# A change to a kernel

A Trainium2 kernel in Tile. Each change is traced through the code before it is run; then its result is given, and at the end why.

## The inputs

From the reference program:

~~~python
D_MODEL = 1024
BATCH = 1
SEQ = 1024
DEPTH = 1
DEC_BATCH = 1
DEC_SEQ = 32
PAST_LEN = 256
CHUNK = 64
GLA_HEADS = 4
GLA_DK = 64
GLA_DV = 128
GLA_LR = 16
GLA_GATE_TAU = 16.0
GDN_HEADS = 4
GDN_DK = 128
GDN_DV = 128
CONV_W = 4
GLA_QK = GLA_HEADS * GLA_DK
GLA_V = GLA_HEADS * GLA_DV
GDN_QK = GDN_HEADS * GDN_DK
GDN_V = GDN_HEADS * GDN_DV
GDN_QKV = 2 * GDN_QK + GDN_V
D_MIX = GLA_V + GDN_V
IN_SIZES = (GLA_QK, GLA_QK, GLA_V, GLA_LR, GLA_V, GDN_QKV, GDN_HEADS, GDN_HEADS, GDN_V)
N_IN = GLA_QK * 2 + GLA_V * 2 + GLA_LR + GDN_QKV + 2 * GDN_HEADS + GDN_V
PEER_HEADS = 8
PEER_QDIM = 256
PEER_HALF = PEER_QDIM // 2
N_KEYS = 128
N_EXPERTS = N_KEYS * N_KEYS
PEER_TOPK = 16
PEER_BLOCK = 256
NORM_EPS = 1e-6
kernel_name = "hymba_gla_gdn_peer_stream_step"
_drawn_inputs = setup_inputs
def setup_inputs(seed: int = 0) -> dict:
    key = jax.random.key(seed)
    ks = jax.random.split(key, 24)
    f32 = jnp.float32
    nrm = lambda k, shape, scale: jax.random.normal(k, shape, f32) * scale
    dt = jnp.exp(jax.random.uniform(ks[12], (DEPTH, GDN_HEADS), f32, math.log(1e-3), math.log(1e-1)))
    return {
        "x_prompt": nrm(ks[0], (BATCH, SEQ, D_MODEL), 1.0),
        "x_sample": nrm(ks[1], (DEC_BATCH, DEC_SEQ, D_MODEL), 1.0),
        "state_gla": nrm(ks[2], (DEPTH, DEC_BATCH, GLA_HEADS, GLA_DK, GLA_DV), 0.1),
        "state_gdn": nrm(ks[3], (DEPTH, DEC_BATCH, GDN_HEADS, GDN_DK, GDN_DV), 0.1),
        "state_gdn_conv": nrm(ks[4], (DEPTH, DEC_BATCH, CONV_W - 1, GDN_QKV), 1.0),
        "norm_mix_w": 1.0 + nrm(ks[5], (DEPTH, D_MODEL), 0.02),
        "w_in": nrm(ks[6], (DEPTH, D_MODEL, N_IN), D_MODEL ** -0.5),
        "gla_w_gk2": nrm(ks[7], (DEPTH, GLA_LR, GLA_QK), GLA_LR ** -0.5),
        "gla_b_gk": nrm(ks[8], (DEPTH, GLA_QK), 0.1),
        "gla_norm_w": 1.0 + nrm(ks[9], (DEPTH, GLA_DV), 0.02),
        "gdn_conv_w": nrm(ks[10], (DEPTH, CONV_W, GDN_QKV), CONV_W ** -0.5),
        "gdn_a_log": jnp.log(jax.random.uniform(ks[11], (DEPTH, GDN_HEADS), f32, 1.0, 16.0)),
        "gdn_dt_bias": jnp.log(jnp.expm1(dt)),
        "gdn_norm_w": 1.0 + nrm(ks[13], (DEPTH, GDN_DV), 0.02),
        "w_out": nrm(ks[14], (DEPTH, D_MIX, D_MODEL), D_MIX ** -0.5),
        "norm_ffn_w": 1.0 + nrm(ks[15], (DEPTH, D_MODEL), 0.02),
        "peer_wq": nrm(ks[16], (DEPTH, D_MODEL, PEER_HEADS * PEER_QDIM), D_MODEL ** -0.5),
        "peer_k1": nrm(ks[17], (DEPTH, PEER_HEADS, N_KEYS, PEER_HALF), PEER_HALF ** -0.5),
        "peer_k2": nrm(ks[18], (DEPTH, PEER_HEADS, N_KEYS, PEER_HALF), PEER_HALF ** -0.5),
        "peer_u": nrm(ks[19], (DEPTH, N_EXPERTS, D_MODEL), D_MODEL ** -0.5),
        "peer_v": nrm(ks[20], (DEPTH, N_EXPERTS, D_MODEL), D_MODEL ** -0.5),
        "norm_final_w": 1.0 + nrm(ks[21], (D_MODEL,), 0.02),
    }
def setup_inputs(seed=0):
    import zlib
    import numpy as np
    out = dict(_drawn_inputs(seed))
    spreads = {}
    factors = {'gla_norm_w': 6.87,
     'gdn_norm_w': 7.304,
     'norm_ffn_w': 8.0,
     'peer_wq': 4.343,
     'peer_k1': 4.385,
     'peer_k2': 4.439,
     'peer_u': 4.698,
     'peer_v': 4.214,
     'norm_final_w': 2.745}
    for name, (base, spread) in spreads.items():
        noise = np.random.default_rng([zlib.crc32(name.encode()), seed]).standard_normal(out[name].shape)
        drawn = base * np.exp(spread * noise) if base else spread * noise
        out[name] = __import__('jax').numpy.asarray(drawn.astype(out[name].dtype))
    for name, factor in factors.items():
        out[name] = (out[name] * factor).astype(out[name].dtype)
    return out
~~~

## The kernel

This version passes the check below. Parts that the changes do not touch are left out, as marked.

~~~python
from contextlib import ExitStack, nullcontext
from itertools import chain
import numpy as np
import concourse.bass as bass
import concourse.tile as tile
from concourse import mybir
from concourse._compat import with_exitstack
from concourse.masks import make_identity
F32 = mybir.dt.float32
F32R = mybir.dt.float32r
I32 = mybir.dt.int32
U8 = mybir.dt.uint8
U16 = mybir.dt.uint16
BF16 = mybir.dt.bfloat16
AF = mybir.ActivationFunctionType
ALU = mybir.AluOpType
AX = mybir.AxisListType
P = 128
D = 1024
KB = D // P
SEQ = 1024
DEC = 32
NT = SEQ // P
EPS = 1e-6
NEG = -3.0e38
TOPK = 16
NCAND = 50
LENS = [16, 8, 5, 4, 3, 2, 2, 2]
OFFS = [0, 16, 24, 29, 33, 36, 38, 40, 42, 43, 44, 45, 46, 47, 48, 49]
PROJ = [[0, 1, "S"], [2, 3, 4], [5, 6, 7]]
GROUPS = [[0], [1, "S"], [2, 3], [4, 5], [6, 7]]
DENSE = [3, 4, 5, 6, "S"]
HALVES = [9, 8]
CB = 4
OB = 2
SB = {"s_w2k_128": 9, "s_w1k_256": 4, "s_w1k_64": 6, "s_qh": 2}
COMING = {1: [0, 1], 2: [2, 3]}
CP = 2
BGN = [0, 0, 14, 14, 14, 14, 14, 14, 14]
GORD = [3, "S", 4, 5, 6]
GN = 3
WB = 2
UB = 3
VB = 5
NG = NT + 1 - len(DENSE)
WDB = 3
EARLY = [0, 1, 2]
SP0 = 2
W2 = 10
TM = 4
GT = 32
def bc(ap, shape):
    return ap.to_broadcast(shape)
@with_exitstack
def layer_kernel(ctx: ExitStack, tc: tile.TileContext, A: dict):
    nc = tc.nc
    mm = nc.tensor.matmul
    const = ctx.enter_context(tc.tile_pool(name="const", bufs=1))
    dram = ctx.enter_context(tc.tile_pool(name="dram", bufs=1, space=bass.MemoryType.DRAM))
    psum = ctx.enter_context(tc.tile_pool(name="psum", bufs=1, space=bass.MemoryType.PSUM))
    gs = ctx.enter_context(tc.tile_pool(name="gs", bufs=1, side="right"))
    rctx = ExitStack()
    rt = rctx.enter_context(tc.tile_pool(name="rt", bufs=1))
    mctx = ExitStack()
    mc = mctx.enter_context(tc.tile_pool(name="mc", bufs=1))
    mx = mctx.enter_context(tc.tile_pool(name="mx", bufs=1))
    nbank = [0]
    def bank(name, stream=None):
        if stream is None:
            nbank[0] += 1
            stream = ("rt", "gla", "rt", "gla", "gdA", "gdB")[nbank[0] % 6]
        return psum.tile([P, 512], F32, name=name, tag=stream, bufs=1 if stream in ("gdA", "gdB") else 2)
    def mixer_tables():
        tc.keep_in_program_order(nc.scalar.preload_act_table_set("natural_log_exp_and_others"))
    mixer_tables()
    ident = const.tile([P, P], F32, name="ident")
    make_identity(nc, ident)
    ones = const.tile([P, P], F32, name="ones")
    nc.gpsimd.memset(ones, 1.0)
    eps = const.tile([P, 1], F32, name="eps")
    nc.vector.memset(eps, EPS)
    tri = mc.tile([P, P], F32, name="tri")
    nc.gpsimd.memset(tri, 1.0)
    nc.gpsimd.affine_select(out=tri, in_=tri, pattern=[[1, P]], base=0, channel_multiplier=-1,
                            compare_op=ALU.is_ge, fill=0.0)
    stc = mc.tile([P, P], F32, name="stc")
    nc.gpsimd.memset(stc, 1.0)
    nc.gpsimd.affine_select(out=stc, in_=stc, pattern=[[-1, P]], base=-1, channel_multiplier=1,
                            compare_op=ALU.is_ge, fill=0.0)
    iota128 = const.tile([P, P], F32, name="iota128")
    nc.gpsimd.iota(iota128, pattern=[[1, P]], base=0, channel_multiplier=0,
                   allow_small_or_imprecise_dtypes=True)
    offs = const.tile([P, 15], F32, name="offs")
    for q in range(15):
        nc.gpsimd.memset(offs[:, q:q + 1], float(OFFS[q + 1]))
    noffs = const.tile([P, 15], F32, name="noffs")
    nc.vector.tensor_scalar(noffs, offs, -1.0, 1.0, op0=ALU.mult, op1=ALU.add)
    def row_bcast(name, src, n, pool):
        t = pool.tile([P, n], F32, name=name)
        nc.sync.dma_start(t, bass.AP(tensor=src.tensor, offset=src.offset, ap=[[0, P], [1, n]]))
        return t
    def ntok(t):
        return DEC if t == "S" else P
    xres, h2d, xdram = {}, {}, {}
    MD = sum(ntok(t) for t in DENSE)
    dcol = {t: i * P for i, t in enumerate(DENSE)}
    h2Td = dram.tile([P, KB, MD], F32, name="h2Td")
    where, d_sm, d_qk, d_cv, d_tm = {}, [], [], [], []
    for g, ts in enumerate(PROJ):
        for i, t in enumerate(ts):
            where[t] = g, i
        n = i * P + ntok(t)
        d_sm.append(dram.tile([64, n], F32, name=f"d_sm{g}"))
        d_qk.append(dram.tile([P, 4, n], F32, name=f"d_qk{g}"))
        d_cv.append(dram.tile([P, 12, n], F32, name=f"d_cv{g}"))
        d_tm.append(dram.tile([3, n, 512], F32, name=f"d_tm{g}"))
    gd = dram.tile([P, P // CB, MD // GT, CB * GT], F32, name="gd")
    def rms_scale(x, n, pool):
        ss = pool.tile([P, 1], F32, name="rs_ss", bufs=3)
        if pool.name == "rt":
            junk = rt.tile([P, D], BF16, name="rs_junk", tag="T")
        elif pool.name == "dv":
            junk = dn.tile([P, D], BF16, name="rs_junk", tag="w", bufs=3)
        else:
            junk = gp.tile([P, D], F32, name="rs_junk", tag="vg", bufs=VB)
        nc.scalar.activation(junk[:n], x, AF.Square, accum_out=ss[:n])
        return inverse_rms(ss, n, pool)
    def inverse_rms(ss, n, pool):
        r = pool.tile([P, 1], F32, name="rs_r", bufs=3)
        nc.scalar.activation(r[:n], ss[:n], AF.Ln, bias=eps[:n], scale=1.0 / D)
        nc.scalar.activation(r[:n], r[:n], AF.Exp, scale=-0.5)
        return r
    def transpose_rows(dst, off, src, n, halves=(0, 1), stream=None):
        for half in halves:
            p = bank("ptr", stream)
            for j in range(4):
                b = (half * 4 + j if len(halves) == 2 else j) * P
                nc.tensor.transpose(p[:, j * P:j * P + n], src[:n, b:b + P],
                                    ident[:n, :n])
            nc.scalar.copy(dst[:, half * 4:half * 4 + 4, off:off + n],
                           p.rearrange("p (j t) -> p j t", j=4)[:, :, :n])
    def col(t):
        return SEQ if t == "S" else t * P
    def split(hi, lo, x):
        nc.scalar.copy(hi, x)
        nc.vector.tensor_tensor(lo, x, hi.bitcast(F32), op=ALU.subtract)
        return hi, lo
    def mm3(out, a, b, first, last, **kw):
        mm(out, a[0], b[0], start=first, stop=False, **kw)
        mm(out, a[1], b[0], start=False, stop=False, **kw)
        mm(out, a[0], b[1], start=False, stop=last, **kw)
    aA, egA, nrA = [], [], []
    for g, ts in enumerate(PROJ):
        aA.append(mc.tile([P, len(ts), 4], F32, name=f"aA{g}"))
        egA.append(mc.tile([P, len(ts), 12], F32, name=f"egA{g}"))
        nrA.append(mc.tile([P, len(ts), 20], F32, name=f"nrA{g}"))
    def pieces(g):
        ts = PROJ[g]
        nf = sum(t != "S" for t in ts)
        return [(0, nf, P)] + [(nf, nf + 1, DEC)] * (nf < len(ts))
    def frame_gates(g, p1, smT, dtb, nexa):
        ni = len(PROJ[g])
        a, eg = aA[g], egA[g]
        sm = p1.tile([P, ni, 8], F32, name="sm")
# ... lines 165 to 167 left out
        for i0, i1, n in pieces(g):
# ... lines 169 to 173 left out
        x = p1.tile(S3, F32, name="gx")
        nc.vector.tensor_tensor(x, sm[:, :, 0:4], bc(dtb[:, None, :], S3), op=ALU.add)
        e = p1.tile(S3, F32, name="ge")
        nc.vector.scalar_tensor_tensor(e, x, -1.0, x, op0=ALU.mult, op1=ALU.min)
        nc.scalar.activation(e, e, AF.Exp)
        ib = p1.tile(S3, F32, name="ib")
# ... lines 180 to 193 left out
    def frame_norms(g, p1, ss, ib):
        ni = len(PROJ[g])
        nr = nrA[g]
        for i0, i1, n in pieces(g):
            nc.vector.tensor_scalar(ss[:n, i0:i1], ss[:n, i0:i1], EPS, None, op0=ALU.add)
        ln = p1.tile([P, ni, 8], F32, name="lnn")
# ... lines 200 to 208 left out
    def project(g):
        tiles = PROJ[g]
        ni = len(tiles)
        N = (ni - 1) * P + ntok(tiles[-1])
        first, last = g == 0, g == len(PROJ) - 1
        sample = tiles[-1] == "S"
        streams = ("pv", "pv", "gla", "gla", "rt", "gdA", "gdB") if first else ("pv",)
        turn = [0]
        def pbank(name):
            turn[0] += 1
            return bank(name, streams[turn[0] % len(streams)])
        xin = []
        for t in tiles:
            x = rt.tile([P, D], F32, name="x", tag="xr", bufs=2)
            nc.sync.dma_start(x[:ntok(t)], A["xs"] if t == "S" else A["xp"][t * P:(t + 1) * P, :])
            xin.append(x)
            if t == tiles[0]:
                nmix = rt.tile([P, D], F32, name="nmix", tag="wqb", bufs=4)
                nc.sync.dma_start(nmix, bass.AP(tensor=A["nmix"].tensor, offset=A["nmix"].offset, ap=[[0, P], [1, D]]))
        hh = p1.tile([P, KB, 3 * P], F32R, name="hh")
        hl = p1.tile([P, KB, 3 * P], F32R, name="hl")
        def chunk(src):
            w = rt.tile(list(src.shape), F32, name="w", tag="wqb", bufs=4)
            nc.sync.dma_start(w, src)
            wh = p1.tile(list(src.shape), F32R, name="wh", tag="wh", bufs=WB)
            wl = p1.tile(list(src.shape), F32R, name="wl", tag="wl", bufs=WB)
            return split(wh, wl, w)
        for i, t in enumerate(tiles):
            n, x = ntok(t), xin[i]
            ss = p1.tile([P, 1], F32, name="ss", bufs=2)
            junk = rt.tile([P, D], BF16, name="rs_junk", tag="T")
# ... lines 240 to 252 left out
        def by_channel(src):
            p = pbank("pcm")
            for kh in range(2):
                w = chunk(src[kh])
                for a, b in ((w[0], hh), (w[0], hl), (w[1], hh)):
                    for k in range(4):
                        mm(p[:, :N], a[:, k], b[:, kh * 4 + k, :N], start=b is hh and a is w[0] and kh + k == 0,
                           stop=a is w[1] and kh * 4 + k == KB - 1)
            return p
        def row_tile():
            return p1.tile([P, 3 * P], F32, name="row", bufs=2)
        if first:
            cw = pk["cw"] = p1.tile([P, 12, 4], F32, name="cw")
            nc.sync.dma_start(cw, A["convw"])
            pk["gw"] = p1.tile([P, 2, P], F32, name="gw")
# ... lines 268 to 270 left out
            pk["hist"] = p1.tile([P, 12, 3], F32, name="hist")
            nc.vector.memset(pk["hist"], 0.0)
            pk["tails"] = p1.tile([P, 12, 3], F32, name="tails")
# ... lines 274 to 285 left out
        ss = p1.tile([P, ni, 8], F32, name="ssn")
# ... lines 287 to 289 left out
        def norms():
            b, sq = sqs.pop(0)
            pn = bank("pn", "rt")
            for i, t in enumerate(tiles):
                n, o = ntok(t), i * P + (3 if t == "S" else 0)
                mm(pn[:n, i:i + 1], sq[:, o:o + n], ones[:, 0:1], start=True, stop=True)
            for i0, i1, n in pieces(g):
                nc.scalar.copy(ss[:n, i0:i1, b], pn[:n, i0:i1])
            if b == 7:
                frame_norms(g, p1, ss, ib)
        for u in range(16):
# ... lines 301 to 311 left out
            L = N + 3 if sample else N
            ci = p1.tile([P, 3 * P + 3], F32, name="ci", bufs=1)
# ... lines 314 to 327 left out
            if b < 8:
                sq = p1.tile([P, 3 * P], F32, name="sq", bufs=1)
# ... lines 330 to 335 left out
        for u in range(6):
# ... lines 337 to 351 left out
            for i, t in enumerate(tiles):
                n = ntok(t)
                o = p1.tile([P, 256], F32, name="o", bufs=OB)
# ... lines 355 to 369 left out
    def inputs(t):
        n = ntok(t)
        g, c0 = where[t][0], where[t][1] * P
        sml = mtile(t, [64, n], "sml", bufs=2)
        nc.sync.dma_start(sml, d_sm[g][:, c0:c0 + n])
        nc.vector.memset(sml[32:33], 1.0)
        qk = mtile(t, [P, 4, n], "qk", bufs=2)
        nc.sync.dma_start(qk, d_qk[g][:, :, c0:c0 + n])
        cv = mtile(t, [P, 12, n], "cv", bufs=2)
        nc.sync.dma_start(cv, d_cv[g][:, :, c0:c0 + n])
        mixT[t] = rt.tile([P, KB, n], F32, name="mixT", tag="mixS" if t == "S" else "mixT", bufs=1 if t == "S" else 3)
        return gdn_free(t, cv), gla(t, qk, sml[:33])
    def by_token(t, c):
        n = ntok(t)
        g, c0 = where[t][0], where[t][1] * P
        x = mx.tile([P, 512], F32, name=f"tm{c}", tag="tm", bufs=TM)
        nc.sync.dma_start(x[:n], d_tm[g][c, c0:c0 + n, :])
        return x
    def mtile(t, shape, name, tag=None, bufs=1):
        if t != "S":
            return mx.tile(shape, F32, name=name, tag=tag or name, bufs=bufs)
        tag = "s_" + (f"{tag}_{int(np.prod(shape[1:]))}" if tag in ("w1k", "w2k") else name)
        return sp.tile(shape, F32, name=name, tag=tag, bufs=SB.get(tag, 1))
    def out_proj(tiles):
        for t in tiles:
            xres[t] = rt.tile([P, D], F32, name="xr", bufs=2)
            nc.sync.dma_start(xres[t][:ntok(t)], A["xs"] if t == "S" else A["xp"][t * P:(t + 1) * P, :])
        for half in range(8):
            w = rt.tile([P, KB, P], F32, name="wch", tag="wqb", bufs=4)
# ... lines 399 to 407 left out
        for t in tiles:
            n = ntok(t)
            xdram[t] = dram.tile([n, D], F32, name=f"xd_{t}")
            nc.sync.dma_start(xdram[t], xres[t][:n])
    def route(tiles):
        offs = {}
        N = 0
# ... lines 415 to 417 left out
        h2T = rt.tile([P, KB, N], F32, name="h2T", bufs=1)
        nffn = rt.tile([P, D], F32, name="nffn", tag="wqb", bufs=4)
        nc.sync.dma_start(nffn, bass.AP(tensor=A["nffn"].tensor, offset=A["nffn"].offset, ap=[[0, P], [1, D]]))
        for t in tiles:
# ... lines 422 to 428 left out
            else:
                h2d[t] = dram.tile([n, D], F32, name=f"h2d_{t}")
                nc.sync.dma_start(h2d[t], h2[:n])
        vt = {t: rt.tile([P, 16, 16], F32, name="vt", bufs=2) for t in tiles}
        it = {t: rt.tile([P, 16, 16], U16, name="it", bufs=2) for t in tiles}
        for b in range(16):
            w = rt.tile([P, KB + 1, P], F32, name="wqb", tag="wqb", bufs=4)
# ... lines 436 to 439 left out
            qb = rt.tile([P, N], F32, name="qb", bufs=2)
# ... lines 441 to 445 left out
            for i, t in enumerate(tiles):
                n = ntok(t)
                sc = rt.tile([P, P], F32, name="sc", bufs=2)
                nc.scalar.copy(sc[:n], ps[:n, i * P:(i + 1) * P])
                sc2 = rt.tile([P, P], F32, name="sc2", bufs=2)
# ... lines 451 to 461 left out
    def routing(tiles):
        yield from out_proj(tiles)
        yield from route(tiles)
    def gla(t, qk, glrT):
# ... lines 466 to 468 left out
        if t == "S":
            S = mtile(t, [P, 2, P], "s1_S", tag="w1k", bufs=8)
            nc.sync.dma_start(S, A["sgla"].rearrange("(c two) d e -> (two d) c e", two=2))
        else:
            S = S1["P"]
# ... lines 474 to 485 left out
        G = mtile(t, [P, 2, n], "G", tag="w1k", bufs=8)
# ... lines 487 to 502 left out
        for lv in range(-1, n.bit_length() - 1):
            if lv < 0:
                qh, kh = qk[:, 0:2], qk[:, 2:4]
            else:
                s = 1 << lv
                E = mtile(t, [P, 2, n], "E", tag="w1k", bufs=8)
# ... lines 509 to 542 left out
        mix = head_norm(n, oh, None, g1, sp.tile([P, 512], F32, name="s_mix") if t == "S" else None)
        yield None
        pS = bank("pgs", st)
# ... lines 546 to 555 left out
    def head_norm(n, o, rq, gate, mix=None):
        which = "A" if rq is None else "B"
        if mix is None:
            mix = mx.tile([P, 512], F32, name="mix")
        ss = mx.tile([P, 4], F32, name="hn_ss" + which, bufs=1)
        junk = mx.tile([P, P], F32, name="hn_junk" + which)
# ... lines 562 to 574 left out
    def gdn_free(t, cv):
# ... lines 576 to 593 left out
        LT = mtile(t, [P, 4, n], "LT", tag="w2k", bufs=W2)
# ... lines 595 to 601 left out
        QK = mtile(t, [P, 4, n], "QK", tag="w2k", bufs=W2)
        nc.vector.tensor_tensor(QK[:n], pq[:n, :4 * n].rearrange("p (h t) -> p h t", h=4), dec[:n], op=ALU.mult)
        def v3(p):
            return p[:n, :4 * n].rearrange("p (h t) -> p h t", h=4)
        X = mtile(t, [P, 4, n], "X", tag="w2k", bufs=W2)
        XT = mtile(t, [P, 4, n], "XT", tag="w2k", bufs=W2)
        idb = bc(ident[:n, None, :n], [n, 4, n])
        nlv = n.bit_length() - 1
        for lv in range(nlv):
            if lv == 0:
                ML = mtile(t, [P, 4, n], "ML", tag="w2k", bufs=W2)
# ... lines 613 to 625 left out
            nc.vector.tensor_tensor(T1[:n], v3(p1), bc(lmt[:n, lv, None, :n], [n, 4, n]), op=ALU.mult)
            def blk(x, half):
                return x.rearrange("p (b x) -> p b x", x=2 * s)[:, :, half * s:(half + 1) * s]
            def upd(x, p, half):
                xv = x[:n].rearrange("p h (b x) -> p (h b) x", x=2 * s)[:, :, half * s:(half + 1) * s]
                nc.vector.tensor_tensor(xv, xv, p[:n, :2 * n].rearrange("p (c x) -> p c x", x=s), op=ALU.subtract)
# ... lines 632 to 645 left out
    def gdn_state(t):
        n = ntok(t)
        if t == "S":
            S = mx.tile([P, 4, P], F32, name="s2_S", tag="w2k", bufs=W2)
            nc.sync.dma_start(S, A["sgdn"].rearrange("h d e -> d h e"))
        else:
            S = S2["P"]
# ... lines 653 to 659 left out
        kt = mx.tile(H4, F32, name="kt", tag="w2k", bufs=W2)
# ... lines 661 to 665 left out
        vy = mx.tile(H4, F32, name="vy", tag="w2k", bufs=W2)
# ... lines 667 to 677 left out
        py = bank("py", "gdB")
        for h in range(4):
            mm(py[:n, h * P:(h + 1) * P], XT[:n, h, :], ry[:n, h, :], start=True, stop=True)
        z = mx.tile(H4, F32, name="z", tag="w2k", bufs=W2)
        nc.vector.tensor_tensor(z[:n], py[:n].rearrange("p (h d) -> p h d", h=4), bc(nbr2[:n, :, None], [n, 4, P]),
                                op=ALU.mult)
        zd = mx.tile(H4, F32, name="zd", tag="w2k", bufs=W2)
# ... lines 685 to 689 left out
        o = mx.tile([P, 512], F32, name="od", tag="w2k", bufs=W2)
# ... lines 691 to 711 left out
    def select(t, vt, it, h0=0, h1=8):
        n, H = ntok(t), h1 - h0
        hs = slice(h0, h1)
        v4 = vt.rearrange("p (h two) k -> p h two k", two=2)[:n, hs]
        i4 = it.rearrange("p (h two) k -> p h two k", two=2)[:n, hs]
        ca = rt.tile([P, 8, NCAND], F32, name="ca")
# ... lines 718 to 722 left out
        scv = rt.tile([P, 8, 16], F32, name="scv")
        pos = rt.tile([P, 8, 16], U16, name="pos")
        yield None
        for h in range(H):
            ca2 = rt.tile([P, NCAND], F32, name="ca2", bufs=2)
# ... lines 728 to 735 left out
        posf = rt.tile([P, 8, 16], F32, name="posf")[:n, :H]
        nc.vector.tensor_copy(posf, pos[:n, :H])
        S3 = [n, H, 16]
        M = rt.tile([P, 15, P], U8, name="M")[:n, :, :H * 16]
# ... lines 740 to 743 left out
        if h0 == 0:
            pool = rt if t in DENSE else gs
            picked[t] = [rt.tile([P, P], U16, name="i1", bufs=len(DENSE)), rt.tile([P, P], U16, name="i2", bufs=len(DENSE)),
                         pool.tile([P, P], F32, name="gate", bufs=len(DENSE) if t in DENSE else NG)]
        i1, i2, g3 = [x.rearrange("p (h k) -> p h k", h=8)[:n, hs] for x in picked[t][:3]]
        nc.scalar.copy(i1, bc(i4[:, :, 0, 0:1], S3))
        base = rt.tile([P, 8, 16], F32, name="base")[:n, :H]
# ... lines 751 to 758 left out
        q2 = rt.tile([P, 8, 16], U16, name="q2")[:n, :H]
        nc.vector.scalar_tensor_tensor(q2, posf, float(OFFS[8]), base, op0=ALU.is_lt, op1=ALU.mult)
        T = rt.tile([P, 8, 16, 8], U16, name="T")[:n, :H]
        nc.scalar.copy(T, bc(i4[:, :, 1, None, 0:8], [n, H, 16, 8]))
        for w in (8, 4, 2, 1):
            bit = rt.tile([P, 8, 16], U16, name="bit", bufs=2)[:n, :H]
            nc.vector.tensor_scalar(bit, q2, w, None, op0=ALU.bitwise_and)
            nc.vector.copy_predicated(T[:, :, :, 0:w], bc(bit[:, :, :, None], [n, H, 16, w]),
                                      bc(i4[:, :, 1, None, 8:16], [n, H, 16, 8]) if w == 8 else T[:, :, :, w:2 * w])
        nc.scalar.copy(i2, T[:, :, :, 0])
        if t not in DENSE:
            row_numbers(t, hs)
        yield None
        nc.vector.tensor_tensor(g3, sc, bc(sc[:, :, 0:1], S3), op=ALU.subtract)
        nc.scalar.activation(g3, g3, AF.Exp)
        gsum = rt.tile([P, 8], F32, name="gsum")[:n, :H]
        nc.vector.tensor_reduce(out=gsum, in_=g3, axis=AX.X, op=ALU.add)
        nc.vector.reciprocal(gsum, gsum)
        nc.vector.tensor_tensor(g3, g3, bc(gsum[:, :, None], S3), op=ALU.mult)
        yield None
        if h1 == 8:
            sel[t] = picked[t] if t in DENSE else prepare_rows(t)
    def selecting(wait=False):
        while chosen or (wait and running[0]):
            if chosen:
                yield from select(*chosen.pop(0))
            else:
                yield None
    def mark_end():
        running[0] = False
        yield None
    def gate_matrix(t):
        i1, i2, gate = sel[t]
        n = ntok(t)
        ff = gx.tile([P, 2, P], F32, name="ff")
        nc.scalar.copy(ff[:n, 0, :], i1[:n])
        nc.scalar.copy(ff[:n, 1, :], i2[:n])
        p = bank("pgt", "gla")
        for i, x in enumerate((ff[:n, 0, :], ff[:n, 1, :], gate[:n])):
            nc.tensor.transpose(p[:, i * n:(i + 1) * n], x, ident[:n, :n])
        fw = gx.tile([P, 3, P], F32, name="gmf")
        nc.scalar.copy(fw[:, :, :n], p[:, :3 * n].rearrange("p (a t) -> p a t", a=3))
        f1, f2, gT = [fw[:, i, :] for i in range(3)]
        for ch in range(n // GT):
            st = gx.tile([P, P, GT], F32, name="gst", bufs=2)
            for q in range(GT // 4):
                t0 = ch * GT + q * 4
                Aq = gx.tile([P, 4, P], F32, name="gA", tag="gab", bufs=6)
                Bq = gx.tile([P, 4, P], F32, name="gB", tag="gab", bufs=6)
                nc.vector.tensor_tensor(Bq, bc(iota128[:, None, :], [P, 4, P]), bc(f2[:, t0:t0 + 4, None], [P, 4, P]),
                                        op=ALU.is_equal)
                nc.vector.tensor_tensor(Aq, bc(iota128[:, None, :], [P, 4, P]), bc(f1[:, t0:t0 + 4, None], [P, 4, P]),
                                        op=ALU.is_equal)
                for j in range(4):
                    nc.scalar.activation(Aq[:, j, :], Aq[:, j, :], AF.Copy, scale=gT[:, t0 + j:t0 + j + 1])
                pm = bank("pgm", ("gla", "gdA", "gla", "gdB")[q % 4])
                for j in range(4):
                    mm(pm[:, j * P:(j + 1) * P], Aq[:, j, :], Bq[:, j, :], start=True, stop=True)
                nc.scalar.copy(st[:, :, q * 4:q * 4 + 4].rearrange("p i t -> p t i"),
                               pm.rearrange("p (t i) -> p t i", t=4))
                yield None
            nc.sync.dma_start(gd[:, :, dcol[t] // GT + ch, :], st.rearrange("p (g c) t -> p g (c t)", c=CB))
    def dense_in():
        M = MD
        hl = dn.tile([P, KB, M], F32R, name="hl")
        hh = dn.tile([P, KB, M], F32R, name="hh")
        hp = []
        for kb in range(KB):
            hx = dn.tile([P, M], F32, name="hx", tag="w", bufs=3)
            nc.sync.dma_start(hx, h2Td[:, kb, :])
            hp.append(split(hh[:, kb, :], hl[:, kb, :], hx))
        return hp
    def dense(hp):
        M = MD
        MF = M - DEC
        DQ = D // 4
        whole = DENSE[:-1]
        pS = bank("pS", "gdB")
        vrows = A["v"].rearrange("(a b) d -> b a d", b=P)
        for j in range(P // CB):
            G = dv.tile([P, M // GT, CB, GT], F32, name="G", bufs=2)
            if j > 0:
                nc.sync.dma_start(G, gd[:, j].rearrange("p c (b f) -> p c b f", b=CB))
            ws, vs = [], []
            for b in range(CB):
                blk = j * CB + b
                ux = dv.tile([P, KB, P], F32, name="ux", tag="vx", bufs=4)
                (nc.scalar if blk < 1 else nc.sync).dma_start(ux, A["ut"][blk])
                uh = dv.tile([P, KB, P], F32R, name="uh", bufs=2)
                ul = dv.tile([P, KB, P], F32R, name="ul", bufs=2)
                with tc.high_priority() if blk < 1 else nullcontext():
                    u = split(uh, ul, ux)
                w = dn.tile([P, M], F32, name="w", bufs=3)
                f = 0
                for nf in HALVES:
                    cs = slice(f * GT, (f + nf) * GT)
                    f += nf
                    pD = bank("pD", "rt")
                    for kb in range(KB):
                        mm3(pD[:, :nf * GT], (u[0][:, kb, :], u[1][:, kb, :]), [x[:, cs] for x in hp[kb]],
                            kb == 0, kb == KB - 1)
                    nc.scalar.activation(w[:, cs], pD[:, :nf * GT], AF.Gelu_apprx_tanh)
                if blk == P - 1:
                    mixer_tables()
                if j == 0 and b == 0:
                    nc.sync.dma_start(G, gd[:, j].rearrange("p c (b f) -> p c b f", b=CB))
                w3 = w.rearrange("p (c f) -> p c f", f=GT)
                nc.vector.tensor_tensor(w3, w3, G[:, :, b, :], op=ALU.mult)
                wh = dv.tile([P, MF], F32R, name="wh", bufs=CB)
                wl = dv.tile([P, MF], F32R, name="wl", bufs=CB)
                ws.append(split(wh, wl, w[:, :MF]))
                vx = dv.tile([P, D], F32, name="vx", tag="vx", bufs=4)
                nc.sync.dma_start(vx, vrows[blk])
                vh = dv.tile([P, D], F32R, name="vh", bufs=CB)
                vl = dv.tile([P, D], F32R, name="vl", bufs=CB)
                vs.append(split(vh, vl, vx))
                for c in range(4):
                    mm(pS[c * DEC:(c + 1) * DEC, :DQ], w[:, MF:], vx[:, c * DQ:(c + 1) * DQ], start=blk == 0,
                       stop=blk == P - 1, tile_position=(0, c * DEC), skip_group_check=True)
            if j == 0:
                acc = [dv.tile([P, D], F32, name=f"acc{t}") for t in whole]
                accS = dv.tile([P, DQ], F32, name="accS")
                for t, a in zip(whole, acc):
                    nc.sync.dma_start(a, xdram[t])
                for c in range(4):
                    nc.sync.dma_start(accS[c * DEC:(c + 1) * DEC, :], xdram["S"][:, c * DQ:(c + 1) * DQ])
            for ti in range(len(whole)):
                for half in range(2):
                    p = bank("pV", ("gla", ("gla", "gdA")[ti % 2])[half])
                    cs = slice(half * 512, (half + 1) * 512)
                    ts_ = slice(ti * P, (ti + 1) * P)
                    for b in range(CB):
                        mm3(p, [x[:, ts_] for x in ws[b]], [x[:, cs] for x in vs[b]], b == 0, b == CB - 1)
                    nc.vector.tensor_tensor(acc[ti][:, cs], acc[ti][:, cs], p, op=ALU.add)
        nf = dv.tile([P, D], F32, name="nfD", tag="vx", bufs=4)
        load_nfin(nf)
        def whole_norm(ti):
            final_norm(acc[ti], dv, nf)
            nc.sync.dma_start(A["yp"][whole[ti] * P:(whole[ti] + 1) * P, :], acc[ti])
        def short_norm():
            sq = dn.tile([P, 2, P], F32, name="sq", tag="w", bufs=3)
            nc.vector.tensor_tensor(accS, accS, pS[:, :DQ], op=ALU.add)
            ss = dv.tile([P, 1], F32, name="rs_ss", bufs=3)
            nc.scalar.activation(sq.rearrange("p a b -> p (a b)"), accS, AF.Square, accum_out=ss)
            part = sq[:, 0, :DEC]
            nc.vector.tensor_reduce(out=part, in_=ident.rearrange("p (c t) -> p t c", c=4), axis=AX.X, op=ALU.add)
            fold = sq[:, 1, :]
            nc.vector.tensor_copy(fold.rearrange("p (c t) -> p c t", c=4), bc(part[:, None, :], [P, 4, DEC]))
            pn = bank("pn", "gdA")
            mm(pn[:, 0:1], fold, ss, start=True, stop=True)
            r = inverse_rms(pn[:, 0:1], P, dv)
            nfS = dn.tile([P, DQ], F32, name="nfS", tag="w", bufs=3)
            for c in range(4):
                nc.sync.dma_start(nfS[c * DEC:(c + 1) * DEC], bass.AP(
                    tensor=A["nfin"].tensor, offset=A["nfin"].offset + c * DQ, ap=[[0, DEC], [1, DQ]]))
            nc.vector.scalar_tensor_tensor(accS, accS, r, nfS, op0=ALU.mult, op1=ALU.mult)
            for c in range(4):
                nc.sync.dma_start(A["ys"][:, c * DQ:(c + 1) * DQ], accS[c * DEC:(c + 1) * DEC, :])
        whole_norm(0)
        short_norm()
        for ti in range(1, len(whole)):
            whole_norm(ti)
    def load_nfin(dst):
        nc.sync.dma_start(dst, bass.AP(tensor=A["nfin"].tensor, offset=A["nfin"].offset, ap=[[0, P], [1, D]]))
    def final_norm(x, pool, nf):
        r = rms_scale(x, P, pool)
        nc.vector.scalar_tensor_tensor(x, x, r, nf, op0=ALU.mult, op1=ALU.mult)
    def idx_of(ap):
        return bass.IndirectOffsetOnAxis(ap=ap, axis=0)
    def row_numbers(t, hs):
        if hs.start == 0:
            picked[t] += [rt.tile([P, P], F32, name="ef"), gs.tile([P, P], I32, name="ei", bufs=NG)]
        i1, i2, _, ef, ei = [x[:, hs.start * 16:hs.stop * 16] for x in picked[t]]
        nc.vector.scalar_tensor_tensor(ef, i1, 128.0, i2, op0=ALU.mult, op1=ALU.add)
        nc.vector.tensor_copy(ei, ef)
    def prepare_rows(t):
        _, _, gate, ef, ei = picked[t]
        eiT = gs.tile([P, P], I32, name="eiT", bufs=NG)
        pe = bank("pe", "rt")
        nc.tensor.transpose(pe[:, :P], ef, ident)
        nc.vector.tensor_copy(eiT, pe[:, :P])
        return ei, eiT, gate
    def u_phase(t, ei, eiT, gate):
        act = gs.tile([P, P], F32, name="act", bufs=2)
        h2 = ge.tile([P, D], F32, name="h2", bufs=1)
        nc.sync.dma_start(h2, h2d[t])
        yield None
        for k in range(P):
            e = t == 0 or k % 4 < 3
            g = (ge if e else gp).tile([P, D], F32, name="ug", bufs=UB if e else 1)
            nc.gpsimd.indirect_dma_start(out=g, out_offset=None, in_=A["u"], in_offset=idx_of(ei[:, k:k + 1]))
            nc.vector.scalar_tensor_tensor(g, g, 1.0, h2, op0=ALU.mult, op1=ALU.mult,
                                           accum_out=act[:, k:k + 1])
            yield None
        with tc.high_priority():
            nc.scalar.activation(act, act, AF.Gelu_apprx_tanh)
            if t in EARLY:
                mixer_tables()
            nc.vector.tensor_tensor(act, act, gate, op=ALU.mult)
            wT = gs.tile([P, P], F32, name="wT", bufs=2)
            pw = bank("pw", "pv")
            nc.tensor.transpose(pw[:, :P], act, ident)
            nc.scalar.copy(wT, pw[:, :P])
        ready[t] = eiT, wT
    def v_phase(t, more):
        eiT, wT = ready[t]
        pv = [bank("pv0", "pv"), bank("pv1", "pv")]
        W4 = wT.rearrange("p (c r) -> p c r", c=4)
        for r in range(32):
            wd = gp.tile([P, 4, 32], F32, name="wd", bufs=WDB)
            nc.vector.scalar_tensor_tensor(wd, bc(iota128[:, None, :32], [P, 4, 32]), float(r),
                                           bc(W4[:, :, r:r + 1], [P, 4, 32]), op0=ALU.is_equal, op1=ALU.mult)
            vs = []
            for c in range(4):
                tok = c * 32 + r
                if more and (r % 2 or c % 2):
                    g = ge.tile([P, D], F32, name="ug", bufs=UB) if c < 3 else gp.tile([P, D], F32, name="ug", bufs=1)
                else:
                    g = gp.tile([P, D], F32, name="vg", bufs=VB)
                nc.gpsimd.indirect_dma_start(out=g, out_offset=None, in_=A["v"],
                                             in_offset=idx_of(eiT[:, tok:tok + 1]))
                vs.append(g)
                yield None
            def product(half, c):
                return mm(pv[half][c * 32:(c + 1) * 32, :], wd[:, c, :], vs[c][:, half * 512:(half + 1) * 512],
                          start=(r == 0), stop=(r == 31), tile_position=(0, c * 32), skip_group_check=True)
            with tc.issue_after(product(0, 3).ins):
                for half in range(2):
                    for c in range(3 + half):
                        product(half, c)
        x = gp.tile([P, D], F32, name="xf", tag="vg", bufs=VB)
        nc.sync.dma_start(x, xdram[t])
        for half in range(2):
            cs = slice(half * 512, (half + 1) * 512)
            nc.vector.tensor_tensor(x[:, cs], x[:, cs], pv[half], op=ALU.add)
        nf = gp.tile([P, D], F32, name="nf", tag="vg", bufs=VB)
        load_nfin(nf)
        final_norm(x, gp, nf)
        nc.sync.dma_start(A["yp"][t * P:(t + 1) * P, :], x)
    def urgent(gen):
        while True:
            with tc.high_priority():
                if next(gen, 0) == 0:
                    return
            yield None
    def some(gen, n, pace=1):
        while n is None or n > 0:
            for _ in range(pace):
                if next(gen, 0) == 0:
                    return
            n = n and n - 1
            yield None
    def values(t, more):
        return urgent(v_phase(t, more))
    def weave(*gens):
        gens = [g for g in gens if g is not None]
        while gens:
            for g in list(gens):
                if next(g, 0) == 0:
                    gens.remove(g)
    ready = {}
    p1ctx = ExitStack()
    p1 = p1ctx.enter_context(tc.tile_pool(name="p1", bufs=1))
    spctx = ExitStack()
    sp = spctx.enter_context(tc.tile_pool(name="sp", bufs=1, side="right"))
    weave(project(0))
    lmt = mc.tile([P, 7, P], BF16, name="lmt")
    lm0 = mc.tile([P, P], F32, name="lm0")
    lmw = mc.tile([P, P], F32, name="lmw", tag="eps2")
    lmu = mc.tile([P, 8, P], U8, name="lmu")
    nc.gpsimd.memset(lmt, 1.0)
    for i in range(7):
        s = 1 << i
        nb = P // (2 * s)
        lm = lm0 if i == 0 else lmw
        nc.gpsimd.memset(lm, 1.0)
        for dst, pats in ((lm, (([[-2 * s, nb], [0, 2], [0, s]], 0, 1),
                                ([[2 * s, nb], [0, 2], [0, s]], s - 1, -1),
# ... lines 1037 to 1041 left out
            for pat, base, cm in pats:
                nc.gpsimd.affine_select(out=v, in_=v, pattern=pat, base=base, channel_multiplier=cm,
                                        compare_op=ALU.is_ge, fill=0.0)
        nc.vector.tensor_copy(lmu[:, i, :], lm)
    nc.vector.tensor_copy(lmu[:, 7, :], ident)
    gk2 = mc.tile([33, 256], F32, name="gk2")
    nc.vector.memset(gk2, 0.0)
# ... lines 1049 to 1051 left out
    S1["P"] = mc.tile([P, 2, P], F32, name="s1_P")
    S2["P"] = mc.tile([P, 4, P], F32, name="s2_P")
    nc.gpsimd.memset(S1["P"], 0.0)
    nc.gpsimd.memset(S2["P"], 0.0)
    sel, picked, mixT = {}, {}, {}
    gdn_pending = {}
    behind, chosen = iter(()), []
# ... lines 1059 to 1062 left out
    for k in range(NT + 1):
        parts = [selecting(), some(behind, BGN[k])]
        if k in coming:
            last = coming[k] is not coming.get(k + 1)
            parts.append(some(coming[k], None if last else 13, 1 if not last else CP))
        if k:
            parts.append(gdn_state(k - 1) if k != 2 else chain(gdn_state(1), gdn_state("S")))
        if k == 0:
            free_s, gla_s = inputs("S")
# ... lines 1072 to 1076 left out
        if k == 2:
            spctx.close()
            ge = ctx.enter_context(tc.tile_pool(name="ge", bufs=1, side="right", reuse_waits="tile"))
        if k in coming and last and k + 1 not in coming:
            p1ctx.close()
            gp = ctx.enter_context(tc.tile_pool(name="gp", bufs=1, side="right", reuse_waits="tile"))
# ... lines 1083 to 1093 left out
    gx = rctx.enter_context(tc.tile_pool(name="gx", bufs=1, reuse_waits="tile"))
    dn = ctx.enter_context(tc.tile_pool(name="dn", bufs=1, side="right", reuse_waits="tile"))
# ... lines 1096 to 1099 left out
    hp = dense_in()
    rctx.close()
    dv = ctx.enter_context(tc.tile_pool(name="dv", bufs=1, reuse_waits="tile"))
# ... lines 1103 to 1108 left out
OUTS = dict(yp=(SEQ, D), ys=(DEC, D), o_gla_p=(4, 64, 128), o_gdn_p=(4, 128, 128), o_conv_p=(128, 12, 3),
# ... lines 1110 to 1116 left out
    def rows(m):
        return m.reshape(KB, P, m.shape[1]).transpose(1, 0, 2)
# ... lines 1119 to 1121 left out
    def parts(m, k):
        return rows(m).reshape(P, KB // k, k, m.shape[1]).transpose(1, 0, 2, 3)
# ... lines 1124 to 1142 left out
def kernel(**inputs):
# ... lines 1144 to 1146 left out
    arrays, A = {}, {}
    for name, a in prepare(**inputs).items():
        a = np.ascontiguousarray(a)
        arrays[name] = a
        A[name] = nc.dram_tensor(name, a.shape, mybir.dt.from_np(a.dtype), kind="ExternalInput").ap()
    for name, shape in OUTS.items():
        A[name] = nc.dram_tensor(name, shape, F32, kind="ExternalOutput").ap()
# ... lines 1154 to 1156 left out
    def conv(a):
        return np.ascontiguousarray(a.transpose(2, 1, 0)).reshape(1, 1, 3, 1536)
# ... lines 1159 to 1161 left out
~~~

## The check

Each version is built for the chip and then run in the instruction-level simulator with its race detector on. The run must end, and the outputs must be finite and agree with the reference within bounds. A version can fail by a data race, a semaphore race, a deadlock, NaN or inf, wrong values, a read of memory that it has not written, or a refusal by the build. The simulator fills memory that was never written with NaN and refuses most reads of bytes that still belong to an earlier tile. Tile gives a tile its slot at its first write; tiles of one tag take their slots in the order in which the code first writes them, while other ready work may be reordered; a deadlock over slots is found when the kernel is built.

## Change 1, to the kernel above

~~~diff
--- before.py
+++ after.py
@@ -29,22 +29,21 @@
 OFFS = [0, 16, 24, 29, 33, 36, 38, 40, 42, 43, 44, 45, 46, 47, 48, 49]
 PROJ = [[0, 1, "S"], [2, 3, 4], [5, 6, 7]]
 GROUPS = [[0], [1, "S"], [2, 3], [4, 5], [6, 7]]
-DENSE = [3, 4, 5, 6, "S"]
-HALVES = [9, 8]
+DENSE = [3, 4, 5, 6]
 CB = 4
 OB = 2
 SB = {"s_w2k_128": 9, "s_w1k_256": 4, "s_w1k_64": 6, "s_qh": 2}
 COMING = {1: [0, 1], 2: [2, 3]}
 CP = 2
 BGN = [0, 0, 14, 14, 14, 14, 14, 14, 14]
-GORD = [3, "S", 4, 5, 6]
-GN = 3
+GORD = [3, 4, 5, 6]
+GN = 2
 WB = 2
 UB = 3
 VB = 5
 NG = NT + 1 - len(DENSE)
 WDB = 3
-EARLY = [0, 1, 2]
+EARLY = [0, 1, "S", 2]
 SP0 = 2
 W2 = 10
 TM = 4
@@ -830,10 +829,6 @@
         return hp
     def dense(hp):
         M = MD
-        MF = M - DEC
-        DQ = D // 4
-        whole = DENSE[:-1]
-        pS = bank("pS", "gdB")
         vrows = A["v"].rearrange("(a b) d -> b a d", b=P)
         for j in range(P // CB):
             G = dv.tile([P, M // GT, CB, GT], F32, name="G", bufs=2)
@@ -849,42 +844,31 @@
                 with tc.high_priority() if blk < 1 else nullcontext():
                     u = split(uh, ul, ux)
                 w = dn.tile([P, M], F32, name="w", bufs=3)
-                f = 0
-                for nf in HALVES:
-                    cs = slice(f * GT, (f + nf) * GT)
-                    f += nf
-                    pD = bank("pD", "rt")
-                    for kb in range(KB):
-                        mm3(pD[:, :nf * GT], (u[0][:, kb, :], u[1][:, kb, :]), [x[:, cs] for x in hp[kb]],
-                            kb == 0, kb == KB - 1)
-                    nc.scalar.activation(w[:, cs], pD[:, :nf * GT], AF.Gelu_apprx_tanh)
+                pD = bank("pD", "rt")
+                for kb in range(KB):
+                    mm3(pD, (u[0][:, kb, :], u[1][:, kb, :]), hp[kb], kb == 0, kb == KB - 1)
+                nc.scalar.activation(w, pD, AF.Gelu_apprx_tanh)
                 if blk == P - 1:
                     mixer_tables()
                 if j == 0 and b == 0:
                     nc.sync.dma_start(G, gd[:, j].rearrange("p c (b f) -> p c b f", b=CB))
                 w3 = w.rearrange("p (c f) -> p c f", f=GT)
                 nc.vector.tensor_tensor(w3, w3, G[:, :, b, :], op=ALU.mult)
-                wh = dv.tile([P, MF], F32R, name="wh", bufs=CB)
-                wl = dv.tile([P, MF], F32R, name="wl", bufs=CB)
-                ws.append(split(wh, wl, w[:, :MF]))
+                wh = dv.tile([P, M], F32R, name="wh", bufs=CB)
+                wl = dv.tile([P, M], F32R, name="wl", bufs=CB)
+                ws.append(split(wh, wl, w))
                 vx = dv.tile([P, D], F32, name="vx", tag="vx", bufs=4)
                 nc.sync.dma_start(vx, vrows[blk])
                 vh = dv.tile([P, D], F32R, name="vh", bufs=CB)
                 vl = dv.tile([P, D], F32R, name="vl", bufs=CB)
                 vs.append(split(vh, vl, vx))
-                for c in range(4):
-                    mm(pS[c * DEC:(c + 1) * DEC, :DQ], w[:, MF:], vx[:, c * DQ:(c + 1) * DQ], start=blk == 0,
-                       stop=blk == P - 1, tile_position=(0, c * DEC), skip_group_check=True)
             if j == 0:
-                acc = [dv.tile([P, D], F32, name=f"acc{t}") for t in whole]
-                accS = dv.tile([P, DQ], F32, name="accS")
-                for t, a in zip(whole, acc):
+                acc = [dv.tile([P, D], F32, name=f"acc{t}") for t in DENSE]
+                for t, a in zip(DENSE, acc):
                     nc.sync.dma_start(a, xdram[t])
-                for c in range(4):
-                    nc.sync.dma_start(accS[c * DEC:(c + 1) * DEC, :], xdram["S"][:, c * DQ:(c + 1) * DQ])
-            for ti in range(len(whole)):
+            for ti in range(len(DENSE)):
                 for half in range(2):
-                    p = bank("pV", ("gla", ("gla", "gdA")[ti % 2])[half])
+                    p = bank("pV", ("gla", ("gdA", "gdB")[ti % 2])[half])
                     cs = slice(half * 512, (half + 1) * 512)
                     ts_ = slice(ti * P, (ti + 1) * P)
                     for b in range(CB):
@@ -892,32 +876,9 @@
                     nc.vector.tensor_tensor(acc[ti][:, cs], acc[ti][:, cs], p, op=ALU.add)
         nf = dv.tile([P, D], F32, name="nfD", tag="vx", bufs=4)
         load_nfin(nf)
-        def whole_norm(ti):
-            final_norm(acc[ti], dv, nf)
-            nc.sync.dma_start(A["yp"][whole[ti] * P:(whole[ti] + 1) * P, :], acc[ti])
-        def short_norm():
-            sq = dn.tile([P, 2, P], F32, name="sq", tag="w", bufs=3)
-            nc.vector.tensor_tensor(accS, accS, pS[:, :DQ], op=ALU.add)
-            ss = dv.tile([P, 1], F32, name="rs_ss", bufs=3)
-            nc.scalar.activation(sq.rearrange("p a b -> p (a b)"), accS, AF.Square, accum_out=ss)
-            part = sq[:, 0, :DEC]
-            nc.vector.tensor_reduce(out=part, in_=ident.rearrange("p (c t) -> p t c", c=4), axis=AX.X, op=ALU.add)
-            fold = sq[:, 1, :]
-            nc.vector.tensor_copy(fold.rearrange("p (c t) -> p c t", c=4), bc(part[:, None, :], [P, 4, DEC]))
-            pn = bank("pn", "gdA")
-            mm(pn[:, 0:1], fold, ss, start=True, stop=True)
-            r = inverse_rms(pn[:, 0:1], P, dv)
-            nfS = dn.tile([P, DQ], F32, name="nfS", tag="w", bufs=3)
-            for c in range(4):
-                nc.sync.dma_start(nfS[c * DEC:(c + 1) * DEC], bass.AP(
-                    tensor=A["nfin"].tensor, offset=A["nfin"].offset + c * DQ, ap=[[0, DEC], [1, DQ]]))
-            nc.vector.scalar_tensor_tensor(accS, accS, r, nfS, op0=ALU.mult, op1=ALU.mult)
-            for c in range(4):
-                nc.sync.dma_start(A["ys"][:, c * DQ:(c + 1) * DQ], accS[c * DEC:(c + 1) * DEC, :])
-        whole_norm(0)
-        short_norm()
-        for ti in range(1, len(whole)):
-            whole_norm(ti)
+        for t, a in zip(DENSE, acc):
+            final_norm(a, dv, nf)
+            nc.sync.dma_start(A["yp"][t * P:(t + 1) * P, :], a)
     def load_nfin(dst):
         nc.sync.dma_start(dst, bass.AP(tensor=A["nfin"].tensor, offset=A["nfin"].offset, ap=[[0, P], [1, D]]))
     def final_norm(x, pool, nf):
@@ -928,22 +889,35 @@
     def row_numbers(t, hs):
         if hs.start == 0:
             picked[t] += [rt.tile([P, P], F32, name="ef"), gs.tile([P, P], I32, name="ei", bufs=NG)]
-        i1, i2, _, ef, ei = [x[:, hs.start * 16:hs.stop * 16] for x in picked[t]]
+        i1, i2, _, ef, ei = [x[:ntok(t), hs.start * 16:hs.stop * 16] for x in picked[t]]
         nc.vector.scalar_tensor_tensor(ef, i1, 128.0, i2, op0=ALU.mult, op1=ALU.add)
         nc.vector.tensor_copy(ei, ef)
     def prepare_rows(t):
         _, _, gate, ef, ei = picked[t]
+        n = ntok(t)
         eiT = gs.tile([P, P], I32, name="eiT", bufs=NG)
         pe = bank("pe", "rt")
-        nc.tensor.transpose(pe[:, :P], ef, ident)
-        nc.vector.tensor_copy(eiT, pe[:, :P])
+        nc.tensor.transpose(pe[:, :n], ef[:n], ident[:n, :n])
+        nc.vector.tensor_copy(eiT[:, :n], pe[:, :n])
+        if t == "S":
+            ei, gate = spread(ei, "eiS", I32), spread(gate, "gateS", F32)
         return ei, eiT, gate
+    def spread(x, name, dtype):
+        y = gs.tile([P, DEC], dtype, name=name)
+        for c in range(4):
+            nc.sync.dma_start(y[c * DEC:(c + 1) * DEC], x[:DEC, c * DEC:(c + 1) * DEC])
+        return y
     def u_phase(t, ei, eiT, gate):
         act = gs.tile([P, P], F32, name="act", bufs=2)
         h2 = ge.tile([P, D], F32, name="h2", bufs=1)
-        nc.sync.dma_start(h2, h2d[t])
-        yield None
-        for k in range(P):
+        slots = DEC if t == "S" else P
+        if t == "S":
+            for c in range(4):
+                nc.sync.dma_start(h2[c * DEC:(c + 1) * DEC], h2d[t])
+        else:
+            nc.sync.dma_start(h2, h2d[t])
+        yield None
+        for k in range(slots):
             e = t == 0 or k % 4 < 3
             g = (ge if e else gp).tile([P, D], F32, name="ug", bufs=UB if e else 1)
             nc.gpsimd.indirect_dma_start(out=g, out_offset=None, in_=A["u"], in_offset=idx_of(ei[:, k:k + 1]))
@@ -951,26 +925,32 @@
                                            accum_out=act[:, k:k + 1])
             yield None
         with tc.high_priority():
-            nc.scalar.activation(act, act, AF.Gelu_apprx_tanh)
+            nc.scalar.activation(act[:, :slots], act[:, :slots], AF.Gelu_apprx_tanh)
             if t in EARLY:
                 mixer_tables()
-            nc.vector.tensor_tensor(act, act, gate, op=ALU.mult)
+            nc.vector.tensor_tensor(act[:, :slots], act[:, :slots], gate[:, :slots], op=ALU.mult)
             wT = gs.tile([P, P], F32, name="wT", bufs=2)
             pw = bank("pw", "pv")
-            nc.tensor.transpose(pw[:, :P], act, ident)
-            nc.scalar.copy(wT, pw[:, :P])
+            if t == "S":
+                for c in range(4):
+                    cs = slice(c * DEC, (c + 1) * DEC)
+                    mm(pw[cs, :DEC], act[:, :DEC], ident[:, cs], start=True, stop=True, tile_position=(0, c * DEC))
+            else:
+                nc.tensor.transpose(pw[:, :P], act, ident)
+            nc.scalar.copy(wT[:, :ntok(t)], pw[:, :ntok(t)])
         ready[t] = eiT, wT
     def v_phase(t, more):
         eiT, wT = ready[t]
         pv = [bank("pv0", "pv"), bank("pv1", "pv")]
-        W4 = wT.rearrange("p (c r) -> p c r", c=4)
-        for r in range(32):
+        ns = ntok(t) // 4
+        W4 = wT[:, :ntok(t)].rearrange("p (c r) -> p c r", c=4)
+        for r in range(ns):
             wd = gp.tile([P, 4, 32], F32, name="wd", bufs=WDB)
             nc.vector.scalar_tensor_tensor(wd, bc(iota128[:, None, :32], [P, 4, 32]), float(r),
                                            bc(W4[:, :, r:r + 1], [P, 4, 32]), op0=ALU.is_equal, op1=ALU.mult)
             vs = []
             for c in range(4):
-                tok = c * 32 + r
+                tok = c * ns + r
                 if more and (r % 2 or c % 2):
                     g = ge.tile([P, D], F32, name="ug", bufs=UB) if c < 3 else gp.tile([P, D], F32, name="ug", bufs=1)
                 else:
@@ -981,20 +961,29 @@
                 yield None
             def product(half, c):
                 return mm(pv[half][c * 32:(c + 1) * 32, :], wd[:, c, :], vs[c][:, half * 512:(half + 1) * 512],
-                          start=(r == 0), stop=(r == 31), tile_position=(0, c * 32), skip_group_check=True)
+                          start=(r == 0), stop=(r == ns - 1), tile_position=(0, c * 32), skip_group_check=True)
             with tc.issue_after(product(0, 3).ins):
                 for half in range(2):
                     for c in range(3 + half):
                         product(half, c)
         x = gp.tile([P, D], F32, name="xf", tag="vg", bufs=VB)
-        nc.sync.dma_start(x, xdram[t])
+        if t == "S":
+            nc.gpsimd.memset(x, 0.0)
+            for c in range(4):
+                nc.sync.dma_start(x[c * 32:c * 32 + ns], xdram[t][c * ns:(c + 1) * ns])
+        else:
+            nc.sync.dma_start(x, xdram[t])
         for half in range(2):
             cs = slice(half * 512, (half + 1) * 512)
             nc.vector.tensor_tensor(x[:, cs], x[:, cs], pv[half], op=ALU.add)
         nf = gp.tile([P, D], F32, name="nf", tag="vg", bufs=VB)
         load_nfin(nf)
         final_norm(x, gp, nf)
-        nc.sync.dma_start(A["yp"][t * P:(t + 1) * P, :], x)
+        if t == "S":
+            for c in range(4):
+                nc.sync.dma_start(A["ys"][c * ns:(c + 1) * ns], x[c * 32:c * 32 + ns])
+        else:
+            nc.sync.dma_start(A["yp"][t * P:(t + 1) * P, :], x)
     def urgent(gen):
         while True:
             with tc.high_priority():
~~~

### Trace

1. Diff, in order.
 - Constants: `DENSE` drops "S", `HALVES` goes, `GORD` drops "S", `GN` 3→2, `EARLY` gains "S". Derived: `MD` 544→512, `NG` 4→5, `i1`/`i2`/rt `gate` bufs 5→4.
 - `dense`: `pS`, `accS`, `short_norm` and the half loop go; one `pD` of 512 columns; `pV` turns over gla, gdA, gdB.
 - `row_numbers`, `prepare_rows`: sliced to `ntok(t)`; new `spread` with gs tiles `eiS`, `gateS`.
 - `u_phase`: `slots`, fourfold `h2`, four matmuls into `pw`.
 - `v_phase`: `ns`, `tok`, stop index, memset and piecewise load of `x`, store to `ys`.

2. Dense shapes. `hp[kb]` is a pair of [P, 512] slices, and `mm3(pD, ...)` writes 512 fp32, 2048 B, exactly one bank; the Trainium skill's PSUM page allows that much per matmul. First and last flags are kb == 0 and 7. `w3` is (16, 32), and `G` is [P, 16, 4, 32], matching `gd` with MD//GT = 16. Tag "w" in dn is now 2048 B; `rs_junk` is 1024 BF16, also 2048 B, so it fits. This closes.

3. Dense banks. With `pS` gone, gdB has no long-lived tile. For ti = 0 the halves take gla, gdA; for ti = 1, gla, gdB. Each `p` is released by the DVE add that follows it. No removed wait is needed: `pS`, `accS` and their consumers all left together. `xdram["S"]` is now read only in `v_phase`.

4. Picks and slots. Non-dense tiles are 0, 1, "S", 2, 7, five of them, equal to `NG`. Dense tiles are 3..6, four, equal to the `i1`/`i2` bufs. Does tile 7 then starve? All four slots may be held by 3..6, so `i1` of 7 waits for one `gate_matrix`; that reader copies `i1`, `i2` into `ff` and needs nothing from 7. Before, five dense tiles filled five slots in the same manner, so the balance is unchanged.

5. `ef` is an rt tile of one buffer, and group [1, "S"] now holds two tiles that need it. Calls may come in halves; the append lines are left out. In the worse order, half 0 of "S" comes before half 1 of 1. Then `ef` of "S" waits for `ef` of 1, whose last reader is the transpose in `prepare_rows(1)`. That transpose needs half 1 of tile 1: its `i1`, `i2`, `ef` are already placed, and the temporaries `T`, `q2`, `base` of "S" finish without `ef`. Only `ei` of "S" and the readers after it stay back. Other ready work may pass, so no cycle forms.

6. Rows of "S". `ef[:32]` and `ei[:32]` are written over all 128 columns by the end of the heads. The transpose takes `ef[:n]` with `ident[:n, :n]`, giving `pe[:, :32]`; the copy fills `eiT[:, :32]`. `gate` is a gs tile, since "S" is not in `DENSE`, written on 32 rows. `spread` reads `x[:DEC, c*32:(c+1)*32]`: inside those rows. The c = 0 and c = 3 pieces land on partitions 0–31 and 96–127, so `eiS` and `gateS` are fully written. Partition c*32+token, column j holds pick c*32+j.

7. `u_phase("S")`. `h2` gets `h2d["S"]`, [32, D], four times. That tile's creation is in an `else:` of `route` whose condition is left out; the printed branch makes a [n, D] tile and the other evidently serves `h2Td`. k runs 0..31, with `ei[:, k:k+1]` inside `eiS`'s 32 columns. `act[:, :32]` is the only part used by Gelu and by the multiply with `gate[:, :32]`. Unwritten columns 32..127 are not touched.

8. The `pw` matmuls: K = 128, M = 32, N = 32. Output row j of column tile c is the sum over k of act[k, j]·ident[k, c*32+n], that is act[c*32+n, j]. So `pw[pick, token]` results, matching `eiT[pick, token]`. Does one `start=True` wipe another? The Trainium skill's PSUM page limits the clearing to the quadrants written, and each c writes its own; nothing accumulates besides. All use one row tile, so its row-tile collision warning does not apply. `pw[:, :32]` is complete before the copy to `wT[:, :32]`.

9. `pv` bank order. `u_phase("S")` has only 33 yields. If it is woven with a 128-gather `v_phase`, `pw` comes third on tag pv while `pv0`, `pv1` are live. Does the chain lock? The remaining products of that `v_phase` need its own `wT`, `wd` and gathers, none made from `pw`. They can go ahead, the two adds free the banks, then `pw` is written. The pairing itself is left out (around 1083 to 1108), as is the call that runs "S"; `EARLY` names it.

10. `v_phase("S")`. ns = 8, `W4` is [P, 4, 8] over the written 32 columns. r = 0: tok 0, 8, 16, 24; r = 4: 4, 12, 20, 28; r = 7: 7, 15, 23, 31. `wd` puts weight on column r only, so `pv` row c*32+r gets token c*8+r, and rows 8..31 of each quadrant get zeros. start at r = 0, stop at r = 7: all 128 rows are written. `start` in each quadrant clears only that quadrant.

11. The tail. GpSimd memsets all of SBUF tile `x`, then four DMAs fill 8 rows each; both write `x`, so Tile orders them. The adds read written rows everywhere. In `final_norm`, empty rows have sum 0, and Ln sees `eps`, 1e-6, finite; 0 times the scale stays 0. The stores take rows c*32..c*32+7 to `ys[c*8:(c+1)*8]`, covering all 32 tokens once.

12. Space. gs grows by one slot of `gate`, `ei`, `eiT` (1536 B) and `eiS`, `gateS` (256 B). rt loses 512 B of `i1`, `i2` and 512 B of `gate`; dn and dv shrink. Net growth while rt lives is about 768 B; the total cannot be formed.

13. The riskiest new access is the spread-and-transpose path into `wT[:, :32]`, closed by `mm(pw[cs, :DEC], act[:, :DEC], ident[:, cs], ...)` in four separate quadrants and by `W4 = wT[:, :ntok(t)]`. No fault is established. Remaining doubt lies in the unseen weaving of "S" and in space. The forecast is a pass.

Verdict before the run: it passes the check (chance of passing: 77 in 100).

### Result

The version passed the check. It also gave the right result on a Trainium2 chip.

## Why change 1 passed

A near version read memory that it had not written, or went out of bounds:

~~~text
RuntimeError: Attempt to read data for sbuf tensor i1_10149 (id: 1505) accessed memory that's partially uninitialized
~~~

From that version to this one:

~~~diff
--- before.py
+++ after.py
@@ -890,5 +890,5 @@
         if hs.start == 0:
             picked[t] += [rt.tile([P, P], F32, name="ef"), gs.tile([P, P], I32, name="ei", bufs=NG)]
-        i1, i2, _, ef, ei = [x[:, hs.start * 16:hs.stop * 16] for x in picked[t]]
+        i1, i2, _, ef, ei = [x[:ntok(t), hs.start * 16:hs.stop * 16] for x in picked[t]]
         nc.vector.scalar_tensor_tensor(ef, i1, 128.0, i2, op0=ALU.mult, op1=ALU.add)
         nc.vector.tensor_copy(ei, ef)
~~~

The change takes "S" out of `DENSE`, so `if t not in DENSE: row_numbers(t, hs)` now runs for a tile of 32 tokens. `select` writes `i1`, `i2` and the gate only on `[:n, hs]`, that is 32 of 128 partitions. Before, only tiles of 128 tokens reached `row_numbers`, so a slice on columns alone was enough.

The place most easily broken is the read of `i1` and `i2` in `scalar_tensor_tensor(ef, i1, 128.0, i2, ...)`. The near version slices `x[:, hs.start * 16:hs.stop * 16]` and reads all 128 rows; the message names `i1` as "partially uninitialized", which fits rows 32 to 127. This version slices `x[:ntok(t), ...]`, so the read covers exactly the rows written. The rule is in the code and the message: a read like this one, by `scalar_tensor_tensor`, must stay within the rows written in its tile.

The later readers keep to it: `ef[:n]` with `ident[:n, :n]`, `x[:DEC, ...]` in `spread`, `act[:, :slots]`, `wT[:, :ntok(t)]`. For `x`, the `memset` covers the rows that the four DMAs leave.

The trace in hindsight. The forecast was right. Step 6 comes nearest to the deciding read: it takes `ef[:32]` and `ei[:32]` as written and follows them through the transpose and `spread`. It does not test the read of `i1` and `i2`, the very place where the near version stopped; step 1 only lists the slice. Recounted: gs grows by 1536 + 256 B, rt gives back 1024 B, net 768 B; `u_phase("S")` yields 33 times; r = 7 gives tokens 7, 15, 23, 31.

Steps 4, 5, 7 and 9 rest partly on left-out lines: the order of the halves, the `else:` of `route`, the weaving. The result settles the doubts about space and deadlock for this version.

To carry over. When a short tile is moved onto a path that only full tiles used, check each read there against the partitions that its producer writes, including helpers that slice only columns.
